# A change to a kernel

A Trainium2 kernel in raw Bass for eight cores. Each change is traced through the code before it is run; then its result is given, and at the end why.

## The inputs

From the reference program:

~~~python
D_MODEL = 1024
BATCH = 32
SEQ = 2048
DEPTH = 2
N_MIXERS = 2
N_MEM = 256
HG_HEADS = 8
HG_DK = D_MODEL // HG_HEADS
HG_DV = D_MODEL // HG_HEADS
D_MIX = HG_HEADS * HG_DV
HG_CHUNK = 16
CONV_WIDTH = 3
XA_HEADS = 4
XA_DH = 128
D_XA = XA_HEADS * XA_DH
D_IN = 4 * D_MIX + D_XA
D_CAT = D_MIX + D_XA
N_HGRN = (DEPTH + 1) // 2
N_CONV = DEPTH // 2
DN_ALPHA = (2 * DEPTH) ** 0.25
DN_BETA = (8 * DEPTH) ** -0.25
LN_EPS = 1e-5
RMS_EPS = 1e-5
kernel_name = "hgrn2_shortconv_memxattn_deepnorm_hybrid"
def setup_inputs(seed: int = 0) -> dict:
    key = jax.random.key(seed)
    ks = jax.random.split(key, 14)
    f32 = jnp.float32
    x = jax.random.normal(ks[0], (BATCH, SEQ, D_MODEL), f32)
    mem = jax.random.normal(ks[1], (BATCH, N_MEM, D_MODEL), f32)
    w_in = jax.random.normal(ks[2], (DEPTH, D_MODEL, D_IN), f32) * D_MODEL ** -0.5
    w_out = jax.random.normal(ks[3], (DEPTH, D_CAT, D_MODEL), f32) * (D_CAT ** -0.5 * DN_BETA)
    ln_g = 1.0 + 0.02 * jax.random.normal(ks[4], (DEPTH, D_MODEL), f32)
    ln_b = 0.02 * jax.random.normal(ks[5], (DEPTH, D_MODEL), f32)
    hgrn_lb_logits = 0.1 * jax.random.normal(ks[6], (N_HGRN + 1, D_MIX), f32)
    hgrn_norm_w = 1.0 + 0.02 * jax.random.normal(ks[7], (N_HGRN, HG_DV), f32)
    conv_w = jax.random.normal(ks[8], (N_CONV, CONV_WIDTH, D_MIX), f32) * CONV_WIDTH ** -0.5
    mem_ln_g = 1.0 + 0.02 * jax.random.normal(ks[9], (D_MODEL,), f32)
    mem_ln_b = 0.02 * jax.random.normal(ks[10], (D_MODEL,), f32)
    w_mem_kv = jax.random.normal(ks[11], (D_MODEL, 2 * D_XA), f32) * D_MODEL ** -0.5
    return {"x": x, "mem": mem, "w_in": w_in, "w_out": w_out, "ln_g": ln_g, "ln_b": ln_b,
            "hgrn_lb_logits": hgrn_lb_logits, "hgrn_norm_w": hgrn_norm_w, "conv_w": conv_w,
            "mem_ln_g": mem_ln_g, "mem_ln_b": mem_ln_b, "w_mem_kv": w_mem_kv}
~~~

## The kernel

This version passes the check below. Parts that the changes do not touch are left out, as marked.

~~~python
import numpy as np
from contextlib import ExitStack
import concourse.bass as bass
import concourse.mybir as mybir
from concourse.bass_utils import run_bass_kernel_spmd
F32 = mybir.dt.float32
BF16 = mybir.dt.bfloat16
AF = mybir.ActivationFunctionType
ALU = mybir.AluOpType
AX = mybir.AxisListType
D = 1024
DIN = 4608
# ... lines 13 to 19 left out
BANKS = "ABCDEFGH"
NRING = 12
NXR = 3
NSTAGE = 8
# ... lines 24 to 30 stand in the diff
        self.eng = eng
        self.met = {}
    def wait_ge(self, sem, value):
        if value > self.met.get(sem.name, 0):
            self.eng.wait_ge(sem, value)
            self.met[sem.name] = value
class Fills:
# ... lines 38 to 40 left out
    def next(self, bank, name):
        self.number[name] = self.count[bank]
        self.count[bank] += 1
# ... lines 44 to 46 left out
SEMS = (
    ["full_" + b for b in BANKS] + ["drained_" + b for b in BANKS]
    + [f"part{i}" for i in range(NRING)] + [f"back{i}" for i in range(NRING)]
    + [f"st_in{i}" for i in range(NSTAGE)] + [f"st_back{i}" for i in range(NSTAGE)]
    + ["cast_dve", "cast_act", "cast_pool"]
    + [f"wo{q}" for q in range(4)] + [f"wo_back{q}" for q in range(4)]
    + ["x_in0", "x_in1", "x_tr0", "x_tr1", "bf_gone0", "bf_gone1", "mem_tr"]
    + [f"{n}{i}" for n in ("res_in", "res_out") for i in range(NXR)]
    + ["lng0", "lng1", "lngm", "lbsub", "param", "lbl", "lbsig", "lbp", "ones", "cmask", "mhalf", "rmseps", "tmpf", "identf", "ident"]
    + ["lf", "en", "ed", "dgx", "scan", "rho", "dsub", "dgd", "carry", "ktb", "qtb", "k_tr", "ub", "state", "sq", "rs", "rg",
       "nmax", "xrec", "pn", "p_tr", "cv0", "cv1", "cv2", "cat1", "halo_in", "halo_out",
       "lnst", "lnag", "lneps", "lnrstd", "lnc", "lnout", "xbb"]
)
class Kernel:
    def __init__(self, nc, es, nseq, slen):
        self.nc, self.nseq, self.slen = nc, nseq, slen
        self.nsub = slen // ST
        self.nsb = nseq * self.nsub
        self.sem = {n: es.enter_context(nc.semaphore(n)) for n in SEMS}
        self.fills = Fills()
        self.schedule()
    def sb(self, es, name, shape, dt):
        return es.enter_context(self.nc.sbuf_tensor(name, list(shape), dt))
    def ps(self, es, name, shape, dt):
        return es.enter_context(self.nc.psum_tensor(name, list(shape), dt))
    def schedule(self):
        nsb = self.nsb
        self.steps = 8 * nsb + 17
        self.mems, self.mem_at, self.tiles, self.tile_at, self.kv_at = [], {}, [], {}, {}
# ... lines 76 to 85 left out
        self.mem_no = {(l, sb, h): m for m, (g, l, sb, h) in enumerate(self.mems)}
        self.tile_no = {(l, sb, tt): n for n, (g, l, sb, tt) in enumerate(self.tiles)}
        jobs = [(g, 0, n) for n, g in enumerate(MEM_STEPS[:2 * self.nseq])]
        jobs += [(t[0], 1, n) for n, t in enumerate(self.tiles)]
        self.jobs = sorted(jobs)
        self.job_at = {g: j for j, (g, kind, n) in enumerate(self.jobs)}
        self.job_of = {(kind, n): j for j, (g, kind, n) in enumerate(self.jobs)}
        self.bf_no = {}
        for j, (g, kind, n) in enumerate(self.jobs):
            if kind == 0 or self.tiles[n][1] == 0:
                self.bf_no[j] = len(self.bf_no)
        for q in range(self.nseq):
            self.kv_at[8 * self.nsub * q - 2 if q else 3] = q
        self.parts = []
        for g in range(self.steps):
            self.parts += [(g, key) for key in self.parts_of(g)]
        self.first = {}
        for n, (g, key) in enumerate(self.parts):
            self.first.setdefault(key, n)
# ... lines 105 to 107 left out
    def number_loads(self):
        self.part_value, self.back_value = {}, {}
        loads, backs = [0] * NRING, [0] * NRING
        for n, (g, key) in enumerate(self.parts):
            i = n % NRING
            if self.first[key] == n:
# ... lines 114 to 118 left out
    def plan_staging(self):
        start = {}
        for n, (g, key) in enumerate(self.parts):
            start.setdefault(g, n)
        plan = []
        for key, n in self.first.items():
            g = self.parts[n][0]
            late = 0
            if n >= NRING:
# ... lines 128 to 137 stand in the diff
        xs = [(-1, 0, 0, tt, "x") for tt in range(4)]
        plan = [xs[0], first[0]] + xs[1:] + first[1:] + rest
        self.items, self.cast_at, self.item_of_part, self.item_of_wo = [], {}, {}, {}
        counts = {"dve": 0, "act": 0, "pool": 0}
        last = [None] * NSTAGE
        uses = [0] * NSTAGE
        for f, (g, late, order, n, kind) in enumerate(plan):
            if kind == "x":
                eng = "act" if n % 2 else "dve"
            elif kind == "part":
                eng = "pool"
                self.item_of_part[n] = f
            else:
# ... lines 151 to 157 stand in the diff
            last[slot] = f
            self.cast_at.setdefault((g, late), []).append(f)
        self.cast_total = counts
    def parts_of(self, g):
# ... lines 162 to 167 left out
        if g in self.mem_at:
            _, l, sb, h = self.mems[self.mem_at[g]]
# ... lines 170 to 174 left out
        if g in self.kv_at:
            keys += [(2, 0, i) for i in range(8)]
        return keys
    def head(self, g):
        return g if 0 <= g < 8 * self.nsb else None
    def group(self, g):
        return g - 13 if 0 <= g - 13 < 8 * self.nsb else None
# ... lines 182 to 205 left out
def tiles(k, es):
# ... lines 207 to 215 left out
    k.ident = k.sb(es, "ident", [128, 128], BF16)
    k.memT = k.sb(es, "memT", [128, 8, 256], BF16)
    k.xTa = [k.sb(es, f"xTa{i}", [128, 8, ST], BF16) for i in range(2)]
    k.xTb = [k.sb(es, f"xTb{i}", [128, 8, ST], BF16) for i in range(2)]
# ... lines 220 to 223 left out
    k.xsb = [k.sb(es, f"xsb{i}", [128, D], BF16) for i in range(2)]
    k.xbb = [k.sb(es, f"xbb{i}", [128, D], BF16) for i in range(2)]
# ... lines 226 to 250 left out
    k.P = k.sb(es, "P", [128, 4, 256], BF16)
    k.PT = k.sb(es, "PT", [128, 8, 128], BF16)
# ... lines 253 to 257 left out
    k.bank = {b: k.ps(es, "p" + b, [128, ST], F32)[:] for b in "ABCFGH"}
    k.pS = k.ps(es, "pS", [128, 2, ST], F32)
    k.bank["D"] = k.pS[:, 0, :]
    k.bank["E"] = k.pS[:, 1, :]
    k.perm = [k.sb(es, f"perm{i}", [128, 1024], F32) for i in range(2)]
    rows = [k.xTb[i][:].rearrange("p k t -> p (k t)").bitcast(F32) for i in range(2)]
    k.stage = [k.perm[0][:], k.perm[1][:], k.KV[:, 1, :].bitcast(F32), k.memT[:].rearrange("p k t -> p (k t)").bitcast(F32),
               rows[0][:, 0:1024], rows[0][:, 1024:2048], rows[1][:, 0:1024], rows[1][:, 1024:2048]]
    k.xfirst = [k.xsb[0], k.xsb[1], k.xbb[0], k.xbb[1]]
def mem_keys(k, q, h):
    return k.KV[:, q % 2, h * 256:(h + 1) * 256]
def mem_values(k, q):
    return k.KV[:, q % 2, 1024:2048].rearrange("p (m j) -> p m j", m=2)
def stores_before(k, job):
    return sum(1 for j in range(job % NXR, job + 1, NXR) if k.jobs[j][1] == 1)
# ... lines 273 to 283 stand in the diff
    if kind == "x":
        return k.xfirst[n][:]
    if kind == "part":
        return k.ring[n % NRING][:].rearrange("p k j -> p (k j)")
# ... lines 288 to 290 left out
def wait_cast(k, q, f):
    kind, n, eng, value, slot, arrived, before = k.items[f]
    q.wait_ge(k.sem[f"st_in{slot}"], arrived)
    if kind == "part" and n >= NRING:
        b, name = k.part_fill[n - NRING]
        q.wait_ge(k.sem["full_" + b], k.fills[name])
        if n - NRING in k.back_value:
            q.wait_ge(k.sem[f"back{n % NRING}"], k.back_value[n - NRING])
# ... lines 299 to 301 left out
def tensor_program(k, pe):
    T, S, F = k.nc.tensor, k.sem, k.fills
    bank = k.bank
    part_no = [0]
    def open_bank(b, name):
        n = F.next(b, name)
        pe.wait_ge(S["drained_" + b], n)
        return bank[b]
    def next_part(b, name):
        n = part_no[0]
        part_no[0] += 1
        k.part_fill.append((b, name))
        if n in k.item_of_part:
            kind, _, eng, value = k.items[k.item_of_part[n]][:4]
            pe.wait_ge(S["cast_" + eng], value)
# ... lines 317 to 319 left out
    def project(b, name, xT):
        w = next_part(b, name)
        p = open_bank(b, name)
        for kc in range(8):
            mm = T.matmul(p, lhsT=w[:, kc, :], rhs=xT[:, kc, :], start=(kc == 0), stop=(kc == 7))
        mm.then_inc(S["full_" + b], 1)
    def hgrn_scores(u):
        pe.wait_ge(S["ktb"], u + 1)
        pe.wait_ge(S["qtb"], u + 1)
        p = open_bank("D", ("sc", u))
        for c in range(4):
            cs = slice(c * 128, (c + 1) * 128)
            mm = T.matmul(p[:, cs], lhsT=k.ktb[:, cs], rhs=k.qtb[u % 2][:, cs], start=True, stop=True)
        mm.then_inc(S["full_D"], 1)
    def key_transpose(u):
        p = open_bank("H", ("kt", u)).bitcast(BF16)
        pe.wait_ge(S["ktb"], u + 1)
        for c in range(4):
# ... lines 338 to 346 stand in the diff
            mm = T.transpose(out=p[:, kc, :], in_=k.xfirst[tt][:, kc * 128:(kc + 1) * 128], identity=k.ident[:])
        mm.then_inc(S["full_" + b], 1)
    def hgrn_states(u):
        if u < KEYS_PE:
            pe.wait_ge(S["drained_H"], F["kt", u])
        else:
            pe.wait_ge(S["k_tr"], 16 * (u - KEYS_PE + 1))
        pe.wait_ge(S["drained_A"], F["v", u])
        p = open_bank("E", ("ds", u))
        for c in range(4):
            cs = slice(c * 128, (c + 1) * 128)
            mm = T.matmul(p[:, cs], lhsT=k.ktok[:, c, :], rhs=k.vb[u % 2][:, cs], start=True, stop=True)
        mm.then_inc(S["full_E"], 1)
    def hgrn_v(u, xT):
        w = next_part("A", ("v", u))
        p = open_bank("A", ("v", u))
        for c in range(4):
            for kc in range(8):
                mm = T.matmul(p[:, c * 128:(c + 1) * 128], lhsT=xT[:, kc, c * 128:(c + 1) * 128], rhs=w[:, kc, :], start=(kc == 0), stop=(kc == 7))
        mm.then_inc(S["full_A"], 1)
    def hgrn_o(u):
        p = open_bank("G", ("o", u))
# ... lines 369 to 371 left out
        for c in range(4):
            cs = slice(c * 128, (c + 1) * 128)
            alone = fresh and c == 0
            mm = T.matmul(p[:, cs], lhsT=k.vb[u % 2][:, cs], rhs=k.Ab[:, cs], start=True, stop=alone)
            if not alone:
                mm = T.matmul(p[:, cs], lhsT=k.Ub[:, cs], rhs=k.qtb[u % 2][:, cs], start=False, stop=True)
        mm.then_inc(S["full_G"], 1)
    def hgrn_ss(u):
        p = open_bank("F", ("ss", u))
        pe.wait_ge(S["sq"], u + 1)
        T.matmul(p, lhsT=k.ones[:], rhs=k.sqb[:], start=True, stop=True).then_inc(S["full_F"], 1)
    def mem_scores(m):
        g, l, sb, h = k.mems[m]
        q = sb // k.nsub
        pe.wait_ge(S["drained_F"], F["q", m])
        pe.wait_ge(S["drained_H"], F["kv", q, 6])
        pe.wait_ge(S["drained_E"], F["kv", q, 7])
        for half, b in enumerate("DE"):
            p = open_bank(b, ("s", m, half))
            for t in range(2):
                ts = slice((2 * half + t) * 128, (2 * half + t + 1) * 128)
                mm = T.matmul(p[:, t * 256:(t + 1) * 256], lhsT=k.qx[:, ts], rhs=mem_keys(k, q, h), start=True, stop=True)
            mm.then_inc(S["full_" + b], 1)
# ... lines 395 to 402 stand in the diff
        mm.then_inc(S["full_H"], 1)
    def out_half(n, half):
        g, l, sb, tt = k.tiles[n]
        b = "BC"[half]
        p = open_bank(b, ("y", l, sb, tt, half))
        pe.wait_ge(S["drained_H"], F["pv", k.mem_no[l, sb, 3]])
# ... lines 409 to 412 left out
        loads = sum(1 for i in range(1, n + 1) if k.tiles[i][1] != k.tiles[i - 1][1])
        for j in range(12):
            if j % 6 == 0:
                if loads:
                    pe.wait_ge(S[f"wo{2 * half + j // 6}"], 16 * loads)
                else:
                    pe.wait_ge(S["cast_pool"], k.items[k.item_of_wo["wo0", 6 * half + 3 * (j // 6) + 2]][3])
            row = k.cat_row(l, sb, ROWS[j])[0]
# ... lines 421 to 427 stand in the diff
            p = open_bank(b, ("kv", q, i))
            if i < 4:
                for kc in range(8):
                    mm = T.matmul(p[:, 0:256], lhsT=w[:, kc, :], rhs=k.memT[:, kc, :], start=(kc == 0), stop=(kc == 7))
            else:
                for mc in range(2):
                    for kc in range(8):
                        mm = T.matmul(p[:, mc * 128:(mc + 1) * 128], lhsT=k.memT[:, kc, mc * 128:(mc + 1) * 128], rhs=w[:, kc, :], start=(kc == 0), stop=(kc == 7))
            mm.then_inc(S["full_" + b], 1)
    pe.wait_ge(S["ones"], 1)
    pe.wait_ge(S["ident"], 1)
# ... lines 439 to 445 stand in the diff
        if u is not None:
# ... lines 447 to 454 stand in the diff
            key_transpose(ub)
        if ub is not None:
            project("C", ("zg", ub), k.xTa[ub // 8 % 2])
            hgrn_scores(ub)
            hgrn_states(ub)
        if m is not None:
            l, sb = k.mems[m][1:3]
            if l == 1:
                for sem, value in rows_there(k, sb):
                    pe.wait_ge(sem, value)
# ... lines 465 to 472 stand in the diff
            mem_scores(m)
        if n is not None:
            out_half(n, 1)
        late = n is None and uc is not None
        if ub is not None and not late:
            hgrn_ss(ub)
        if mb is not None:
            mem_read(mb)
        if uc is not None:
            sb = uc // 8
            for sem, value in rows_there(k, sb):
                pe.wait_ge(sem, value)
            project("A", ("zb", uc), k.xTb[sb % 2])
            if ub is not None and late:
                hgrn_ss(ub)
            project("B", ("zc", uc), k.xTb[sb % 2])
            project("C", ("zs", uc), k.xTb[sb % 2])
            project("D", ("za", uc), k.xTb[sb % 2])
        if g in k.kv_at:
            keys_values(k.kv_at[g])
def scalar_program(k, act):
    A, S, F = k.nc.scalar, k.sem, k.fills
    bank = k.bank
    A.dma_start(out=k.lbl, in_=k.lbl_d[:, :, :]).then_inc(S["lbl"], 16)
    A.dma_start(out=k.convw[:], in_=k.cw_d[:, :, :]).then_inc(S["param"], 16)
    with k.nc.allow_non_contiguous_dma(reason="one value for each partition"):
        A.dma_start(out=k.normw, in_=k.nw_d[:, :]).then_inc(S["param"], 16)
    def forget(u):
        act.wait_ge(S["ktb"], u)
        act.wait_ge(S["full_A"], F["zf", u])
        A.activation(out=k.thf[:], in_=bank["A"], func=AF.Tanh, scale=0.5).then_inc(S["drained_A"], 1)
    def query(u):
        act.wait_ge(S["qtb"], u)
        act.wait_ge(S["full_B"], F["zq", u])
        A.activation(out=k.qf[:], in_=bank["B"], func=AF.Silu).then_inc(S["drained_B"], 1)
    def gate(u):
        if u >= 1:
            act.wait_ge(S["drained_G"], F["o", u - 1])
        act.wait_ge(S["full_C"], F["zg", u])
        A.activation(out=k.gf[:], in_=bank["C"], func=AF.Silu).then_inc(S["drained_C"], 1)
# ... lines 513 to 517 left out
    def values(u):
# ... lines 519 to 521 left out
        A.copy(out=k.vb[u % 2][:], in_=bank["A"]).then_inc(S["drained_A"], 1)
# ... lines 523 to 530 left out
    def squares(u):
        if u >= 1:
            act.wait_ge(S["full_F"], F["ss", u - 1])
        act.wait_ge(S["full_G"], F["o", u])
        A.activation(out=k.sqb[:], in_=bank["G"], func=AF.Square).then_inc(S["sq"], 1)
    def rms(u):
        act.wait_ge(S["rg"], u)
        act.wait_ge(S["full_F"], F["ss", u])
        A.activation(out=k.rs[:], in_=bank["F"], func=AF.Ln, scale=1.0 / 128.0, bias=k.rmseps).then_inc(S["drained_F"], 1)
        act.wait_ge(S["drained_F"], F["ss", u])
        A.activation(out=k.rs[:], in_=k.rs[:], func=AF.Exp, scale=-0.5).then_inc(S["rs"], 1)
    def mem_query(m):
        if m >= 1:
            act.wait_ge(S["full_E"], F["s", m - 1, 1])
# ... lines 545 to 551 stand in the diff
            b = "DE"[t // 2]
            e = A.activation(out=k.P[:, t, :], in_=bank[b][:, t % 2 * 256:(t % 2 + 1) * 256], func=AF.Exp, bias=k.nmax[:, t:t + 1], accum_out=k.xsum[:, t:t + 1])
            if t % 2 == 1:
                e.then_inc(S["drained_" + b], 1)
    def mem_row(m):
        g, l, sb, h = k.mems[m]
        out, prev = row_of(k, l, sb, 8 + h)
        if prev >= 0:
            act.wait_ge(S["full_C"], F["y", l, prev, 3, 1])
        act.wait_ge(S["full_H"], F["pv", m])
        A.copy(out=out, in_=bank["H"]).then_inc(S["drained_H"], 1)
    def conv_b(uc):
# ... lines 564 to 566 left out
        A.copy(out=k.bcp[:], in_=bank["A"]).then_inc(S["drained_A"], 1)
# ... lines 568 to 572 left out
    def conv_gate(uc):
        act.wait_ge(S["cat1"], uc)
        act.wait_ge(S["full_C"], F["zs", uc])
        A.activation(out=k.sg[:], in_=bank["C"], func=AF.Silu).then_inc(S["drained_C"], 1)
# ... lines 577 to 583 stand in the diff
        if q == 1:
            act.wait_ge(S["cast_pool"], k.cast_total["pool"])
            act.wait_ge(S["cast_dve"], k.cast_total["dve"])
        if q >= 2:
            last = k.mem_no[1, k.nsub * (q - 1) - 1, 3]
            act.wait_ge(S["full_E"], F["s", last, 1])
            act.wait_ge(S["full_H"], F["pv", last])
        for i in range(8):
            b = "HE"[i % 2]
            act.wait_ge(S["full_" + b], F["kv", q, i])
            if i < 4:
                A.copy(out=mem_keys(k, q, i), in_=bank[b][:, 0:256]).then_inc(S["drained_" + b], 1)
            else:
                h = i - 4
                A.copy(out=mem_values(k, q)[:, :, h * 128:(h + 1) * 128], in_=bank[b][:, 0:256].rearrange("p (m j) -> p m j", m=2)).then_inc(S["drained_" + b], 1)
    def casts(g, late):
        for f in k.cast_at.get((g, late), ()):
            kind, n, eng, value, slot = k.items[f][:5]
            if eng == "act":
                wait_cast(k, act, f)
# ... lines 604 to 610 stand in the diff
    x_columns(3)
    act.wait_ge(S["lbsub"], 1)
    A.activation(out=k.lbp[:, 2, :], in_=k.lbp[:, 2, :], func=AF.Tanh, scale=0.5).then_inc(S["lbsig"], 1)
    act.wait_ge(S["lbp"], 3)
    act.wait_ge(S["rmseps"], 1)
    act.wait_ge(S["param"], 32)
    for g in range(k.steps):
        u, ub, uc = k.head(g), k.head(g - 1), k.group(g)
        m, mb, before = k.mem_at.get(g), k.mem_at.get(g - 1), k.job_at.get(g - 1)
# ... lines 620 to 628 left out
        if before in k.bf_no:
            bf_rows(before)
# ... lines 631 to 641 left out
        if mb is not None:
            mem_row(mb)
# ... lines 644 to 653 left out
def vector_program(k, dve):
    V, S, F = k.nc.vector, k.sem, k.fills
    bank = k.bank
# ... lines 657 to 661 left out
        V.tensor_tensor(out=k.Ab[:].rearrange("p (c t) -> p c t", c=4), in0=bank["D"].rearrange("p (c t) -> p c t", c=4),
                        in1=k.cmask[:].unsqueeze(1).to_broadcast([128, 4, 128]), op=ALU.mult).then_inc(S["drained_D"], 1)
    def states(u):
# ... lines 665 to 671 left out
        for c in range(4):
# ... lines 673 to 675 left out
            if fresh and c == 0:
                dve.wait_ge(S["full_E"], F["ds", u])
                V.tensor_copy(W[:], bank["E"][:, cs]).then_inc(S["state"], 1)
# ... lines 679 to 683 left out
            V.scalar_tensor_tensor(out=W[:], in0=W[:], scalar=dg[:, 4 + c:5 + c], in1=bank["E"][:, cs], op0=ALU.mult, op1=ALU.add).then_inc(S["state" if c < 3 else "drained_E"], 1)
    def scan(u):
# ... lines 686 to 689 left out
        V.tensor_tensor_scan(out=k.Bt[:], data0=onesb, data1=k.lf[:], initial=0.0, op0=ALU.mult, op1=ALU.add).then_inc(S["scan"], 1)
        dve.wait_ge(S["scan"], u + 1)
        V.tensor_copy(k.rho[:, h, 1:5], B3[:, :, 64]).then_inc(S["rho"], 1)
        dve.wait_ge(S["rho"], u + 1)
        V.tensor_tensor(out=k.lf[:].rearrange("p (c t) -> p c t", c=4), in0=B3,
                        in1=k.rho[:, h, 1:5].unsqueeze(2).to_broadcast([128, 4, 128]), op=ALU.subtract).then_inc(S["dsub"], 1)
        V.tensor_tensor(out=k.dg[u % 2][:, 0:4], in0=k.rho[:, h, 1:5], in1=k.rho[:, h, 0:4], op=ALU.subtract).then_inc(S["dgd"], 1)
        dve.wait_ge(S["dgd"], u + 1)
        V.tensor_tensor(out=k.rho[:, h, 0:1], in0=k.rho[:, h, 4:5], in1=k.Bt[:, ST - 1:ST], op=ALU.subtract).then_inc(S["carry"], 1)
    def keys(u):
        h = u % 8
        if u >= 1:
            if u - 1 < KEYS_PE:
                dve.wait_ge(S["full_H"], F["kt", u - 1])
            else:
                dve.wait_ge(S["k_tr"], 16 * (u - KEYS_PE))
            dve.wait_ge(S["full_D"], F["sc", u - 1])
        dve.wait_ge(S["en"], u + 1)
        V.scalar_tensor_tensor(out=k.ktb[:], in0=k.thf[:], scalar=-1.0, in1=k.En[:], op0=ALU.add, op1=ALU.mult).then_inc(S["ktb"], 1)
# ... lines 709 to 712 left out
        V.scalar_tensor_tensor(out=k.qtb[u % 2][:], in0=k.qf[:], scalar=k.lbp[:, 2, h:h + 1], in1=k.lf[:], op0=ALU.mult, op1=ALU.mult).then_inc(S["qtb"], 1)
    def mem_max(m):
# ... lines 715 to 718 left out
        V.tensor_reduce(out=k.nmax[:], in_=k.pS[:].rearrange("p b (t j) -> p (b t) j", t=2), axis=AX.X, op=ALU.max, negate=True).then_inc(S["nmax"], 1)
    def mem_recip(m):
        dve.wait_ge(S["pn"], m)
        dve.wait_ge(S["drained_E"], F["s", m, 1])
        V.reciprocal(out=k.xrec[:], in_=k.xsum[:]).then_inc(S["xrec"], 1)
    def residual(job, half):
        g, l, sb, tt = tile_of(k, job)
# ... lines 726 to 728 left out
        dve.wait_ge(S["full_" + b], F["y", l, sb, tt, half])
        V.scalar_tensor_tensor(out=xr[:, hs], in0=xr[:, hs], scalar=ALPHA, in1=bank[b], op0=ALU.mult, op1=ALU.add).then_inc(S["drained_" + b], 1)
    def ln_stats(job, half):
# ... lines 732 to 734 left out
        else:
            g, l, sb, tt = t
            b = "BC"[half]
            dve.wait_ge(S["drained_" + b], F["y", l, sb, tt, half])
        V.bn_stats(out=k.lnst[job % 2][:, half, :], in_=k.xr[job % NXR][:, half * 512:(half + 1) * 512]).then_inc(S["lnst"], 1)
# ... lines 740 to 746 left out
    def ln_center(job):
        mv, xr = k.lnmv[job % 2], k.xr[job % NXR]
        dve.wait_ge(S["lnst"], 2 * job + 2)
        V.bn_aggr(out=mv[:, 0:2], in_=k.lnst[job % 2][:].rearrange("p a b -> p (a b)")).then_inc(S["lnag"], 1)
        dve.wait_ge(S["lnag"], job + 1)
        V.tensor_scalar(out=mv[:, 1:2], in0=mv[:, 1:2], scalar1=LN_EPS, scalar2=None, op0=ALU.add).then_inc(S["lneps"], 1)
        gam = ln_params(job)[0]
        V.scalar_tensor_tensor(out=xr[:], in0=xr[:], scalar=mv[:, 0:1], in1=gam[:], op0=ALU.subtract, op1=ALU.mult).then_inc(S["lnc"], 1)
    def ln_out(job):
# ... lines 756 to 759 left out
        V.scalar_tensor_tensor(out=xr[:], in0=xr[:], scalar=mv[:, 2:3], in1=bet[:], op0=ALU.mult, op1=ALU.add).then_inc(S["lnout"], 1)
    def hgrn_out(u):
        out, prev = row_of(k, 0, u // 8, u % 8)
        if prev >= 0:
            dve.wait_ge(S["full_C"], F["y", 0, prev, 3, 1])
        dve.wait_ge(S["full_G"], F["o", u])
        dve.wait_ge(S["rg"], u + 1)
        V.scalar_tensor_tensor(out=out, in0=bank["G"], scalar=k.normw, in1=k.gf[:], op0=ALU.mult, op1=ALU.mult).then_inc(S["drained_G"], 1)
    def conv_product(uc):
# ... lines 769 to 773 left out
        V.tensor_tensor(out=k.ubuf[:, 2:ST + 2], in0=bank["B"], in1=k.bcp[:], op=ALU.mult).then_inc(S["drained_B"], 1)
    def conv_taps(uc):
# ... lines 776 to 778 left out
        V.scalar_tensor_tensor(out=k.cv[:], in0=k.ubuf[:, 1:ST + 1], scalar=k.convw[:, 1, c:c + 1], in1=k.cv[:], op0=ALU.mult, op1=ALU.add).then_inc(S["cv1"], 1)
        dve.wait_ge(S["cv1"], uc + 1)
        V.scalar_tensor_tensor(out=k.cv[:], in0=k.ubuf[:, 0:ST], scalar=k.convw[:, 0, c:c + 1], in1=k.cv[:], op0=ALU.mult, op1=ALU.add).then_inc(S["cv2"], 1)
    def conv_out(uc):
# ... lines 783 to 785 left out
        V.tensor_tensor(out=k.sg[:], in0=bank["D"], in1=k.sg[:], op=ALU.mult).then_inc(S["drained_D"], 1)
        if prev >= 0:
            dve.wait_ge(S["full_C"], F["y", 1, prev, 3, 1])
        dve.wait_ge(S["drained_D"], F["za", uc])
        dve.wait_ge(S["cv2"], uc + 1)
        V.tensor_tensor(out=out, in0=k.sg[:], in1=k.cv[:], op=ALU.mult).then_inc(S["cat1"], 1)
    def casts(g, late):
        for f in k.cast_at.get((g, late), ()):
            kind, n, eng, value, slot = k.items[f][:5]
            if eng == "dve":
                wait_cast(k, dve, f)
# ... lines 797 to 809 stand in the diff
    dve.wait_ge(S["lbl"], 16)
    V.tensor_tensor(out=k.lbp[:, 2, :], in0=k.lbl[:, 0, :], in1=k.lbl[:, 1, :], op=ALU.subtract).then_inc(S["lbsub"], 1)
    dve.wait_ge(S["lbsig"], 1)
    V.tensor_scalar(out=k.lbp[:, 0, :], in0=k.lbp[:, 2, :], scalar1=-0.25, scalar2=0.25, op0=ALU.mult, op1=ALU.add).then_inc(S["lbp"], 1)
    dve.wait_ge(S["lbp"], 1)
    V.tensor_scalar(out=k.lbp[:, 1, :], in0=k.lbp[:, 0, :], scalar1=-1.0, scalar2=1.0, op0=ALU.mult, op1=ALU.add).then_inc(S["lbp"], 1)
    V.tensor_scalar(out=k.lbp[:, 2, :], in0=k.lbp[:, 0, :], scalar1=-1.0, scalar2=None, op0=ALU.mult).then_inc(S["lbp"], 1)
    dve.wait_ge(S["lbp"], 3)
    dve.wait_ge(S["ones"], 1)
    dve.wait_ge(S["cmask"], 1)
# ... lines 820 to 826 stand in the diff
        if ub is not None:
            mask_scores(ub)
            states(ub)
# ... lines 830 to 839 stand in the diff
            residual(job, 1)
        if job is not None:
            ln_stats(job, 1)
# ... lines 843 to 850 left out
            conv_product(uc)
            conv_taps(uc)
            conv_out(uc)
# ... lines 854 to 864 stand in the diff
        if uc // 8 % k.nsub == 0:
            P.memset(k.ubuf[:, 0:2], 0.0).then_inc(S["halo_in"], 1)
        else:
            pool.wait_ge(S["halo_out"], uc - 7)
            P.tensor_copy(k.ubuf[:, 0:2], k.halo[:, uc % 8, :]).then_inc(S["halo_in"], 1)
    def halo_out(uc):
        pool.wait_ge(S["drained_B"], F["zc", uc])
        P.tensor_copy(k.halo[:, uc % 8, :], k.ubuf[:, ST:ST + 2]).then_inc(S["halo_out"], 1)
    def rstd(job):
        mv = k.lnmv[job % 2]
        pool.wait_ge(S["lneps"], job + 1)
        P.tensor_tensor(out=mv[:, 2:3], in0=mv[:, 1:2], in1=k.mhalf, op=ALU.pow).then_inc(S["lnrstd"], 1)
    def rms_gate(u):
        pool.wait_ge(S["drained_C"], F["zg", u])
        pool.wait_ge(S["rs"], u + 1)
        P.tensor_tensor(out=k.gf[:], in0=k.gf[:], in1=k.rs[:], op=ALU.mult).then_inc(S["rg"], 1)
    def mem_norm(m):
        pool.wait_ge(S["xrec"], m + 1)
        for t in range(4):
            e = P.tensor_scalar(out=k.P[:, t, :], in0=k.P[:, t, :], scalar1=k.xrec[:, t:t + 1], scalar2=1.0, op0=ALU.mult, op1=ALU.mult)
        e.then_inc(S["pn"], 1)
    def store(job):
        t = tile_of(k, job)
        if t is None:
            return
        g, l, sb, tt = t
        pool.wait_ge(S["lnout"], job + 1)
        dst = (k.x1_d, k.y_d)[l]
        P.dma_start(out=dst[sb * ST + tt * 128:sb * ST + (tt + 1) * 128, :], in_=k.xr[job % NXR][:]).then_inc(S[f"res_out{job % NXR}"], 16)
    def casts(g, late):
        for f in k.cast_at.get((g, late), ()):
            kind, n, eng, value, slot = k.items[f][:5]
            if eng == "pool":
                wait_cast(k, pool, f)
                P.tensor_copy(cast_target(k, kind, n, slot), k.stage[slot]).then_inc(S["cast_pool"], 1)
    P.memset(k.tmpf, 1.0).then_inc(S["tmpf"], 1)
    pool.wait_ge(S["tmpf"], 1)
    P.affine_select(out=k.cv[:, 0:128], in_=k.tmpf, pattern=[[-1, 128]], compare_op=ALU.is_equal, fill=0.0, base=0, channel_multiplier=1).then_inc(S["identf"], 1)
    pool.wait_ge(S["identf"], 1)
    P.tensor_copy(k.ident[:], k.cv[:, 0:128]).then_inc(S["ident"], 1)
    P.affine_select(out=k.cmask[:], in_=k.tmpf, pattern=[[1, 128]], compare_op=ALU.is_ge, fill=0.0, base=0, channel_multiplier=-1).then_inc(S["cmask"], 1)
    P.memset(k.rmseps, RMS_EPS).then_inc(S["rmseps"], 1)
    P.memset(k.mhalf, -0.5).then_inc(S["mhalf"], 1)
    P.memset(k.rho[:], 0.0)
    P.tensor_copy(k.ones[:], k.tmpf).then_inc(S["ones"], 1)
    pool.wait_ge(S["mhalf"], 1)
    casts(-1, 0)
# ... lines 912 to 919 stand in the diff
            halo_in(uc)
        if job is not None:
            rstd(job)
        if ub is not None:
            rms_gate(ub)
        if m is not None:
            mem_norm(m)
        if job is not None:
# ... lines 928 to 935 stand in the diff
        pool.wait_ge(S[f"res_out{i}"], 16 * stores_before(k, last))
def sync_program(k, sp):
    Y, S, F = k.nc.sync, k.sem, k.fills
    def load_part(n):
        if n >= len(k.parts) or n in k.item_of_part:
            return
        l, c, a = key = k.parts[n][1]
        first = k.first[key]
        b, name = k.part_fill[n - NRING]
        sp.wait_ge(S["full_" + b], F[name])
        if n - NRING in k.back_value:
            sp.wait_ge(S[f"back{n % NRING}"], k.back_value[n - NRING])
        sp.wait_ge(S[f"back{first % NRING}"], k.back_value[first])
# ... lines 949 to 953 left out
    def stage():
        while staged[0] < len(k.items):
            kind, n, eng, value, slot, arrived, before = k.items[staged[0]]
            if before is not None and before not in handled:
                return
            if before is not None and k.items[before][0] == "wo1":
                sp.wait_ge(S[f"st_back{slot}"], 16 * (1 + sum(1 for i in k.items[:before] if i[0] == "wo1" and i[4] == slot)))
            if slot == 3 and before is None:
                if 0 not in passes:
                    return
                sp.wait_ge(S["full_H"], F["kv", 0, 6])
                sp.wait_ge(S["full_E"], F["kv", 0, 7])
# ... lines 966 to 974 left out
    def write_back(g, late):
        handled.update(leaving)
        leaving.clear()
        stage()
        for f in k.cast_at.get((g, late), ()):
            kind, n, eng, value, slot = k.items[f][:5]
            sp.wait_ge(S["cast_" + eng], value)
            if kind == "part":
                l, c, a = k.parts[n][1]
                dst = k.wkvB[a, :, :] if l == 2 else k.winB[l, c, a, :, :]
                Y.dma_start(out=dst, in_=k.ring[n % NRING][:].rearrange("p k j -> p (k j)")).then_inc(S[f"back{n % NRING}"], 16)
            if kind == "wo1":
                Y.dma_start(out=k.woutB[1, n // 3, :, n % 3 * 1024:(n % 3 + 1) * 1024], in_=k.stage[slot].bitcast(BF16)[:, 0:1024]).then_inc(S[f"st_back{slot}"], 16)
            (leaving if kind == "wo1" else handled).add(f)
            stage()
    def load_wo(l, q, after):
        b = "BC"[q // 2]
        g, pl, sb, tt = k.tiles[after]
        sp.wait_ge(S["full_" + b], F["y", pl, sb, tt, q // 2])
        sp.wait_ge(S[f"wo_back{q}"], 16)
        if l == 1:
            for slot in range(4):
                sp.wait_ge(S[f"st_back{slot}"], 16 * sum(1 for i in k.items if i[0] == "wo1" and i[4] == slot))
        Y.dma_start(out=k.wo[q][:].rearrange("p k j -> p (k j)"), in_=k.woutB[l, q, :, :]).then_inc(S[f"wo{q}"], 16)
    def x_transpose(sb, tt):
        n = 4 * (sb - 1) + tt
        if sb >= 2:
            sp.wait_ge(S["full_F"], F["q", k.mem_no[0, sb - 2, 3]])
            sp.wait_ge(S["full_C"], F["zg", 8 * (sb - 2) + 7])
        sp.wait_ge(S[f"x_in{tt % 2}"], 16 * (n // 2 + 1))
        Y.dma_start_transpose(out=k.xTa[sb % 2][:, :, tt * 128:(tt + 1) * 128], in_=k.xsb[tt % 2][:]).then_inc(S[f"x_tr{tt % 2}"], 16)
    def key_transpose(u):
        if u >= 1:
            sp.wait_ge(S["full_E"], F["ds", u - 1])
        sp.wait_ge(S["ktb"], u + 1)
        if u == KEYS_PE:
            sp.wait_ge(S["drained_H"], F["kt", u - 1])
        Y.dma_start_transpose(out=k.ktok[:], in_=k.ktb[:]).then_inc(S["k_tr"], 16)
# ... lines 1013 to 1018 stand in the diff
        t = tile_of(k, job)
        if job >= NXR:
            before = job - NXR
            bt = tile_of(k, before)
            if before in k.bf_no:
                sp.wait_ge(S["xbb"], k.bf_no[before] + 1)
            if bt is not None:
                sp.wait_ge(S[f"res_out{before % NXR}"], 16 * stores_before(k, before))
        if t is None:
            i = k.jobs[job][2]
            src = k.mem_d[i * 128:(i + 1) * 128, :]
        else:
            g, l, sb, tt = t
            if l == 1:
                done = k.job_of[1, k.tile_no[0, sb, tt]]
                sp.wait_ge(S[f"res_out{done % NXR}"], 16 * stores_before(k, done))
            src = (k.x_d, k.x1_d)[l][sb * ST + tt * 128:sb * ST + (tt + 1) * 128, :]
        Y.dma_start(out=k.xr[job % NXR][:], in_=src).then_inc(S[f"res_in{job % NXR}"], 16)
    def rows_away(job):
        x = k.bf_no[job]
        t = tile_of(k, job)
        sp.wait_ge(S["xbb"], x + 1)
        if t is None:
            i = k.jobs[job][2]
            Y.dma_start(out=k.memn_d[i * 128:(i + 1) * 128, :], in_=k.xbb[x % 2][:]).then_inc(S[f"bf_gone{x % 2}"], 16)
            return
        g, l, sb, tt = t
        if sb >= 2:
            last = 8 * (sb - 2) + 7
            sp.wait_ge(S["full_D"], F["za", last])
            sp.wait_ge(S["full_F"], F["q", k.mem_no[1, sb - 2, 3]])
        Y.dma_start_transpose(out=k.xTb[sb % 2][:, :, tt * 128:(tt + 1) * 128], in_=k.xbb[x % 2][:]).then_inc(S[f"bf_gone{x % 2}"], 16)
    def mem_transpose(q):
        if q >= 1:
# ... lines 1053 to 1059 stand in the diff
    load_rows(0)
    Y.dma_start(out=k.lng[1][:], in_=k.mg_d[0:1, :].partition_broadcast(128)).then_inc(S["lngm"], 16)
    Y.dma_start(out=k.lnb[1][:], in_=k.mb_d[0:1, :].partition_broadcast(128)).then_inc(S["lngm"], 16)
    write_back(-1, 0)
# ... lines 1064 to 1068 left out
            reloaded[0] += 1
    for g in range(k.steps):
        u, ub, uc = k.head(g), k.head(g - 1), k.group(g)
        m, n, before = k.mem_at.get(g), k.tile_at.get(g), k.job_at.get(g - 1)
# ... lines 1073 to 1086 stand in the diff
            for q in range(2, 4):
                load_wo(k.tiles[n + 1][1], q, n)
# ... lines 1089 to 1101 stand in the diff
            Y.dma_start(out=k.lnb[0][:], in_=k.lnb_d[0:1, :].partition_broadcast(128)).then_inc(S["lng0"], 16)
# ... lines 1103 to 1110 stand in the diff
            Y.dma_start(out=k.lng[1][:], in_=k.lng_d[1:2, :].partition_broadcast(128)).then_inc(S["lng1"], 16)
            Y.dma_start(out=k.lnb[1][:], in_=k.lnb_d[1:2, :].partition_broadcast(128)).then_inc(S["lng1"], 16)
def build(nseq, slen):
    nc = bass.Bass("TRN2", target_bir_lowering=False)
    with ExitStack() as es:
        k = Kernel(nc, es, nseq, slen)
        pe, act, dve, pool, sp = (Queue(e) for e in (nc.tensor, nc.scalar, nc.vector, nc.gpsimd, nc.sync))
# ... lines 1118 to 1123 left out
        sync_program(k, sp)
# ... lines 1125 to 1140 left out
def kernel(**inputs):
    x = np.ascontiguousarray(np.asarray(inputs["x"], dtype=np.float32))
    mem = np.ascontiguousarray(np.asarray(inputs["mem"], dtype=np.float32))
    Bt, S, _ = x.shape
    nseq = Bt // NCORES
    key = (nseq, S)
    if key not in _NC_CACHE:
        _NC_CACHE[key] = build(nseq, S)
    nc = _NC_CACHE[key]
# ... lines 1150 to 1170 left out
~~~

## The check

Each version is built for the chip and then run in the instruction-level simulator with its race detector on. The run must end, and the outputs must be finite and agree with the reference within bounds. A version can fail by a data race, a semaphore race, a deadlock, NaN or inf, wrong values, a read of memory that it has not written, or a refusal by the build. The simulator fills memory that was never written with NaN and refuses most reads of bytes that still belong to an earlier tile.

## Change 1, to the kernel above

~~~diff
--- before.py
+++ after.py
@@ -24,7 +24,8 @@
 TABLE_LOG = "natural_log_exp_and_others"
 TABLE_SILU = "silu_and_others"
 MEM_STEPS = (0, 1, 7, 8, 13, 14, 15, 16)
-KEYS_PE = 20
+BY_PE = 21
+KEYS_PE = BY_PE - 1
 ROWS = (8, 9, 10, 11, 0, 1, 2, 3, 4, 5, 6, 7)
 class Queue:
     def __init__(self, eng):
@@ -128,10 +129,12 @@
                 gp = self.parts[n - NRING][0]
                 front = (gp in range(8 * self.nsb)) * 3 + (gp >= 1) + (gp in self.mem_at)
                 late = int(gp == g - 1 and n - NRING - start[gp] >= front)
+            if g > 12:
+                late = int(key[:2] != (1, 8))
             plan.append((g - 1, late, 0, n, "part"))
         for i in range(12):
             plan.append((7 + i // 6, 1, 1, i, "wo0"))
-            plan.append((16 + i // 3, 1, 1, i, "wo1"))
+            plan.append((9 + i // 3, 1, 1, i, "wo1"))
         plan.sort()
         first = [p for p in plan if p[0] < 0]
         rest = [p for p in plan if p[0] >= 0]
@@ -151,7 +154,7 @@
                 eng = "pool"
                 self.item_of_wo[kind, n] = f
             counts[eng] += 1
-            slots = (0, 1, 2, 4, 5, 6, 7) if g < 7 else (0, 1, 2, 3, 6, 7) if g < 16 else (0, 1, 2, 3)
+            slots = (0, 1, 2, 4, 5, 6, 7) if g < 7 else (0, 1, 2, 3, 6, 7) if g < 18 else (0, 1, 2, 3)
             slot = min(slots, key=lambda i: -1 if last[i] is None else last[i])
             uses[slot] += 1
             self.items.append((kind, n, eng, counts[eng], slot, 16 * uses[slot], last[slot]))
@@ -273,11 +276,34 @@
 def tile_of(k, job):
     g, kind, n = k.jobs[job]
     return k.tiles[n] if kind == 1 else None
-def bf_gone(k, job):
+def by_pe(k, job):
+    return k.jobs[job][0] + 1 < BY_PE and (k.jobs[job][1] == 1 or k.jobs[job][2] < 2)
+def rows_read(k, job):
+    if by_pe(k, job):
+        return k.sem["full_H"], k.fills["yt", job]
     x = k.bf_no[job]
-    return k.sem[f"bf_gone{x % 2}"], 16 * (x // 2 + 1)
+    same = [j for j, no in k.bf_no.items() if no % 2 == x % 2 and no <= x and not by_pe(k, j)]
+    return k.sem[f"bf_gone{x % 2}"], 16 * len(same)
 def rows_there(k, sb):
-    return [bf_gone(k, k.job_of[1, k.tile_no[0, sb, tt]]) for tt in range(4)]
+    jobs = [k.job_of[1, k.tile_no[0, sb, tt]] for tt in range(4)]
+    return [(k.sem["drained_H"], k.fills["yt", job]) if by_pe(k, job) else rows_read(k, job) for job in jobs]
+def x_step(sb, tt):
+    return 8 * (sb - 1) + 2 + tt
+def x_read(k, sb, tt):
+    if x_step(sb, tt) < BY_PE:
+        return k.sem["full_H"], k.fills["xt", sb, tt]
+    before = [(b, t) for b in range(1, sb + 1) for t in range(tt % 2, 4, 2) if (b, t) <= (sb, tt) and x_step(b, t) >= BY_PE]
+    return k.sem[f"x_tr{tt % 2}"], 16 * len(before)
+def x_there(k, sb):
+    return [(k.sem["drained_H"], k.fills["xt", sb, tt]) if x_step(sb, tt) < BY_PE else x_read(k, sb, tt) for tt in range(4)]
+def mem_by_pe(k, m):
+    return k.mems[m][0] + 1 < BY_PE
+def p_read(k, m):
+    if mem_by_pe(k, m):
+        return k.sem["full_H"], k.fills["pt", m]
+    return k.sem["p_tr"], 16 * (m + 1 - sum(1 for i in range(m) if mem_by_pe(k, i)))
+def wait_slots(k, q, slots):
+    q.wait_ge(k.sem["cast_pool"], max(i[3] for i in k.items if i[4] in slots and i[2] == "pool"))
 def wo_piece(k, i):
     return k.wo[i // 3][:].rearrange("p k j -> p (k j)")[:, i % 3 * 1024:(i % 3 + 1) * 1024]
 def cast_target(k, kind, n, slot):
@@ -338,9 +364,14 @@
             cs = slice(c * 128, (c + 1) * 128)
             mm = T.transpose(out=p[:, cs], in_=k.ktb[:, cs], identity=k.ident[:])
         mm.then_inc(S["full_H"], 1)
+    def transpose_rows(name, x):
+        p = open_bank("H", name).bitcast(BF16).rearrange("p (k t) -> p k t", k=8)
+        for kc in range(8):
+            mm = T.transpose(out=p[:, kc, :], in_=x[:, kc * 128:(kc + 1) * 128], identity=k.ident[:])
+        mm.then_inc(S["full_H"], 1)
     def x_transpose(tt):
         b = "EFGH"[tt]
-        p = open_bank(b, ("xt", tt)).bitcast(BF16).rearrange("p (k t) -> p k t", k=8)
+        p = open_bank(b, ("xt", 0, tt)).bitcast(BF16).rearrange("p (k t) -> p k t", k=8)
         kind, _, eng, value = k.items[tt + (tt > 0)][:4]
         pe.wait_ge(S["cast_" + eng], value)
         for kc in range(8):
@@ -395,8 +426,11 @@
     def mem_read(m):
         g, l, sb, h = k.mems[m]
         q = sb // k.nsub
+        if mem_by_pe(k, m):
+            pe.wait_ge(S["drained_H"], F["pt", m])
+        else:
+            pe.wait_ge(*p_read(k, m))
         p = open_bank("H", ("pv", m))
-        pe.wait_ge(S["p_tr"], 16 * (m + 1))
         PT = k.PT[:].rearrange("p (t m) j -> p m t j", m=2)
         for mc in range(2):
             mm = T.matmul(p, lhsT=mem_values(k, q)[:, mc, h * 128:(h + 1) * 128], rhs=PT[:, mc], start=(mc == 0), stop=(mc == 1))
@@ -421,7 +455,11 @@
             mm = T.matmul(p, lhsT=k.cat[:, row, tt * 128:(tt + 1) * 128], rhs=k.wo[2 * half + j // 6][:, j % 6, :], start=(j == 0), stop=(j == 11))
         mm.then_inc(S["full_" + b], 1)
     def keys_values(q):
-        pe.wait_ge(S["mem_tr"], 16 * (q + 1))
+        if q == 0:
+            for i in range(2):
+                pe.wait_ge(S["drained_H"], F["yt", k.job_of[0, i]])
+        else:
+            pe.wait_ge(S["mem_tr"], 16 * q)
         for i in range(8):
             b = "HE"[i % 2]
             w = next_part(b, ("kv", q, i))
@@ -439,7 +477,7 @@
     for tt in range(4):
         x_transpose(tt)
     for tt in range(4):
-        pe.wait_ge(S["drained_" + "EFGH"[tt]], F["xt", tt])
+        pe.wait_ge(S["drained_" + "EFGH"[tt]], F["xt", 0, tt])
     for g in range(k.steps):
         u, ub, uc = k.head(g), k.head(g - 1), k.group(g)
         m, mb, n = k.mem_at.get(g), k.mem_at.get(g - 1), k.tile_at.get(g)
@@ -447,8 +485,8 @@
             sb = u // 8
             xT = k.xTa[sb % 2]
             if sb >= 1:
-                pe.wait_ge(S["x_tr0"], 32 * sb)
-                pe.wait_ge(S["x_tr1"], 32 * sb)
+                for sem, value in x_there(k, sb):
+                    pe.wait_ge(sem, value)
             project("A", ("zf", u), xT)
             project("B", ("zq", u), xT)
         if ub is not None and ub < KEYS_PE:
@@ -465,8 +503,19 @@
             project("F", ("q", m), (k.xTa, k.xTb)[l][sb % 2])
         if u is not None:
             hgrn_v(u, xT)
+            sb, tt = u // 8 + 1, u % 8 - 2
+            if 0 <= tt < 4 and sb < k.nsb and g < BY_PE:
+                pe.wait_ge(S[f"x_in{tt % 2}"], 16 * ((4 * (sb - 1) + tt) // 2 + 1))
+                transpose_rows(("xt", sb, tt), k.xsb[tt % 2])
         if n is not None:
             out_half(n, 0)
+        before = k.job_at.get(g - 1)
+        if before in k.bf_no and by_pe(k, before):
+            pe.wait_ge(S["xbb"], k.bf_no[before] + 1)
+            transpose_rows(("yt", before), k.xbb[k.bf_no[before] % 2])
+        if mb is not None and mem_by_pe(k, mb):
+            pe.wait_ge(S["pn"], mb + 1)
+            transpose_rows(("pt", mb), k.P[:].rearrange("p t j -> p (t j)"))
         if ub is not None:
             hgrn_o(ub)
         if m is not None:
@@ -545,7 +594,8 @@
         act.wait_ge(S["full_F"], F["q", m])
         A.activation(out=k.qx[:], in_=bank["F"], func=AF.Copy, scale=XA_SCALE).then_inc(S["drained_F"], 1)
     def mem_exp(m):
-        act.wait_ge(S["p_tr"], 16 * m)
+        if m >= 1:
+            act.wait_ge(*p_read(k, m - 1))
         act.wait_ge(S["xrec"], m)
         act.wait_ge(S["nmax"], m + 1)
         for t in range(4):
@@ -577,7 +627,7 @@
     def bf_rows(job):
         x = k.bf_no[job]
         if x >= 2:
-            act.wait_ge(S[f"bf_gone{x % 2}"], 16 * (x // 2))
+            act.wait_ge(*rows_read(k, [j for j, no in k.bf_no.items() if no == x - 2][0]))
         act.wait_ge(S["lnout"], job + 1)
         A.copy(out=k.xbb[x % 2][:], in_=k.xr[job % NXR][:]).then_inc(S["xbb"], 1)
     def keys_values(q):
@@ -604,7 +654,7 @@
                 A.copy(out=cast_target(k, kind, n, slot), in_=k.stage[slot]).then_inc(S["cast_act"], 1)
     def x_columns(tt):
         b = "EFGH"[tt]
-        act.wait_ge(S["full_" + b], F["xt", tt])
+        act.wait_ge(S["full_" + b], F["xt", 0, tt])
         A.copy(out=k.xTa[0][:, :, tt * 128:(tt + 1) * 128], in_=bank[b].bitcast(BF16).rearrange("p (k t) -> p k t", k=8)).then_inc(S["drained_" + b], 1)
     casts(-1, 0)
     x_columns(1)
@@ -797,13 +847,35 @@
                 V.tensor_copy(cast_target(k, kind, n, slot), k.stage[slot]).then_inc(S["cast_dve"], 1)
     def x_columns(tt):
         b = "EFGH"[tt]
-        dve.wait_ge(S["full_" + b], F["xt", tt])
+        dve.wait_ge(S["full_" + b], F["xt", 0, tt])
         V.tensor_copy(k.xTa[0][:, :, tt * 128:(tt + 1) * 128], bank[b].bitcast(BF16).rearrange("p (k t) -> p k t", k=8)).then_inc(S["drained_" + b], 1)
     def key_columns(u):
         if u >= 1:
             dve.wait_ge(S["full_E"], F["ds", u - 1])
         dve.wait_ge(S["full_H"], F["kt", u])
         V.tensor_copy(k.ktok[:].rearrange("p c j -> p (c j)"), bank["H"].bitcast(BF16)[:, 0:ST]).then_inc(S["drained_H"], 1)
+    def columns(name, out):
+        dve.wait_ge(S["full_H"], F[name])
+        V.tensor_copy(out, bank["H"].bitcast(BF16).rearrange("p (k t) -> p k t", k=8)).then_inc(S["drained_H"], 1)
+    def next_x_columns(sb, tt):
+        if sb >= 2:
+            dve.wait_ge(S["full_F"], F["q", k.mem_no[0, sb - 2, 3]])
+            dve.wait_ge(S["full_C"], F["zg", 8 * (sb - 2) + 7])
+        columns(("xt", sb, tt), k.xTa[sb % 2][:, :, tt * 128:(tt + 1) * 128])
+    def row_columns(job):
+        t = tile_of(k, job)
+        if t is None:
+            i = k.jobs[job][2]
+            columns(("yt", job), k.memT[:, :, i * 128:(i + 1) * 128])
+            return
+        g, l, sb, tt = t
+        if sb < 2:
+            wait_slots(k, dve, (4 + 2 * sb, 5 + 2 * sb))
+        columns(("yt", job), k.xTb[sb % 2][:, :, tt * 128:(tt + 1) * 128])
+    def p_columns(m):
+        if m >= 1:
+            dve.wait_ge(S["full_H"], F["pv", m - 1])
+        columns(("pt", m), k.PT[:])
     casts(-1, 0)
     x_columns(0)
     x_columns(2)
@@ -820,7 +892,7 @@
     dve.wait_ge(S["param"], 32)
     for g in range(k.steps):
         u, ub, uc = k.head(g), k.head(g - 1), k.group(g)
-        m, job = k.mem_at.get(g), k.job_at.get(g)
+        m, mb, job, before = k.mem_at.get(g), k.mem_at.get(g - 1), k.job_at.get(g), k.job_at.get(g - 1)
         tile = job is not None and tile_of(k, job) is not None
         if ub is not None and ub < KEYS_PE:
             key_columns(ub)
@@ -830,10 +902,21 @@
         if u is not None:
             scan(u)
             keys(u)
+            sb, tt = u // 8 + 1, u % 8 - 2
+            if 0 <= tt < 4 and sb < k.nsb and g < BY_PE:
+                next_x_columns(sb, tt)
+        if before in k.bf_no and by_pe(k, before) and not tile:
+            row_columns(before)
+        if mb is not None and mem_by_pe(k, mb) and not tile:
+            p_columns(mb)
         if m is not None:
             mem_max(m)
         if tile:
             residual(job, 0)
+            if before in k.bf_no and by_pe(k, before):
+                row_columns(before)
+            if mb is not None and mem_by_pe(k, mb):
+                p_columns(mb)
         if job is not None:
             ln_stats(job, 0)
         if tile:
@@ -854,11 +937,10 @@
 def pool_program(k, pool):
     P, S, F = k.nc.gpsimd, k.sem, k.fills
     def load_x(sb, tt):
-        n = 4 * (sb - 1) + tt
-        if n < 2:
-            b = "EFGH"[tt]
-            pool.wait_ge(S["full_" + b], F["xt", tt])
-        pool.wait_ge(S[f"x_tr{tt % 2}"], 16 * (n // 2))
+        if (sb, tt) in ((1, 0), (1, 1)):
+            pool.wait_ge(S["full_" + "EFGH"[tt]], F["xt", 0, tt])
+        else:
+            pool.wait_ge(*(x_read(k, sb, tt - 2) if tt >= 2 else x_read(k, sb - 1, tt + 2)))
         P.dma_start(out=k.xsb[tt % 2][:], in_=k.x_d[sb * ST + tt * 128:sb * ST + (tt + 1) * 128, :]).then_inc(S[f"x_in{tt % 2}"], 16)
     def halo_in(uc):
         pool.wait_ge(S["cv2"], uc)
@@ -912,8 +994,7 @@
     for g in range(k.steps):
         u, ub, uc = k.head(g), k.head(g - 1), k.group(g)
         m, job = k.mem_at.get(g), k.job_at.get(g)
-        if g < 12:
-            casts(g, 0)
+        casts(g, 0)
         if u is not None and 1 <= u % 8 <= 4 and u // 8 + 1 < k.nsb:
             load_x(u // 8 + 1, u % 8 - 1)
         if uc is not None:
@@ -928,8 +1009,6 @@
             store(job)
         if uc is not None:
             halo_out(uc)
-        if g >= 12:
-            casts(g, 0)
         casts(g, 1)
     for i in range(NXR):
         last = max(j for j in range(len(k.jobs)) if j % NXR == i)
@@ -1013,6 +1092,8 @@
     def p_transpose(m):
         if m >= 1:
             sp.wait_ge(S["full_H"], F["pv", m - 1])
+            if mem_by_pe(k, m - 1):
+                sp.wait_ge(S["drained_H"], F["pt", m - 1])
         sp.wait_ge(S["pn"], m + 1)
         Y.dma_start_transpose(out=k.PT[:], in_=k.P[:].rearrange("p t j -> p (t j)")).then_inc(S["p_tr"], 16)
     def load_rows(job):
@@ -1053,7 +1134,7 @@
             sp.wait_ge(S["full_H"], F["kv", q - 1, 6])
             sp.wait_ge(S["full_E"], F["kv", q - 1, 7])
         for i in range(2):
-            sp.wait_ge(*bf_gone(k, k.job_of[0, 2 * q + i]))
+            sp.wait_ge(*rows_read(k, k.job_of[0, 2 * q + i]))
         Y.dma_start_transpose(out=k.memT[:], in_=k.memn_d[q * NMEM:(q + 1) * NMEM, :]).then_inc(S["mem_tr"], 16)
     passes = set()
     stage()
@@ -1073,14 +1154,16 @@
         if g < 12:
             write_back(g, 0)
         loads(2 * (u is not None) + (ub is not None))
-        if u is not None and 2 <= u % 8 <= 5 and u // 8 + 1 < k.nsb:
+        if u is not None and 2 <= u % 8 <= 5 and u // 8 + 1 < k.nsb and g >= BY_PE:
             x_transpose(u // 8 + 1, u % 8 - 2)
         loads((m is not None) + (u is not None))
         if n is not None and n + 1 < len(k.tiles) and k.tiles[n + 1][1] != k.tiles[n][1]:
             for q in range(2):
                 load_wo(k.tiles[n + 1][1], q, n)
-        if before in k.bf_no:
+        if before in k.bf_no and not by_pe(k, before):
             rows_away(before)
+        if g >= 12:
+            write_back(g, 0)
         if u is not None and u >= KEYS_PE:
             key_transpose(u)
         if n is not None and n + 1 < len(k.tiles) and k.tiles[n + 1][1] != k.tiles[n][1]:
@@ -1089,13 +1172,13 @@
         if g + 1 in k.job_at:
             load_rows(k.job_at[g + 1])
         loads(2 * (uc is not None))
-        if m is not None:
+        if m is not None and not mem_by_pe(k, m):
             p_transpose(m)
         loads(2 * (uc is not None))
         if g in k.kv_at:
             loads(8)
             passes.add(k.kv_at[g])
-        if g + 1 in k.kv_at:
+        if k.kv_at.get(g + 1):
             mem_transpose(k.kv_at[g + 1])
         if g == 1:
             Y.dma_start(out=k.lng[0][:], in_=k.lng_d[0:1, :].partition_broadcast(128)).then_inc(S["lng0"], 16)
@@ -1103,8 +1186,6 @@
         if 12 <= g < 16:
             sp.wait_ge(S["cast_pool"], k.items[k.item_of_wo["wo0", 3 * (g - 12) + 2]][3])
             Y.dma_start(out=k.woutB[0, g - 12, :, :], in_=k.wo[g - 12][:].rearrange("p k j -> p (k j)")).then_inc(S[f"wo_back{g - 12}"], 16)
-        if g >= 12:
-            write_back(g, 0)
         write_back(g, 1)
         if g == last_mem + 1:
             sp.wait_ge(S["lnout"], k.job_at[last_mem] + 1)
~~~

### Trace

**Step 1. Hunks in order.**
- `BY_PE = 21`, `KEYS_PE = BY_PE - 1`: still 20.
- `plan_staging`: `late` for parts with g > 12; wo1 moves from steps 16–19 to 9–12; slots 6 and 7 (`xTb[1]`) stay usable up to g = 17.
- Helpers `by_pe`, `rows_read`, `rows_there`, `x_read`, `x_there`, `mem_by_pe`, `p_read`, `wait_slots`: they choose `full_H`/`drained_H` or a DMA semaphore.
- PE: `transpose_rows` into bank H under names xt, yt, pt; `mem_read` and `keys_values` waits altered.
- ACT: `mem_exp`, `bf_rows` waits altered.
- DVE: `columns`, `next_x_columns`, `row_columns`, `p_columns` drain H into `xTa`, `xTb`/`memT`, `PT`; the loop places them.
- Pool: `load_x` waits altered; `casts(g, 0)` always first.
- SP: DMA transposes skipped for the early steps; `write_back(g, 0)` moved earlier.

**Step 2. Staging.** Is wo1 data in slot 6 or 7 overwritten by `row_columns` before its write-back? `wait_slots` waits only for `cast_pool`. The parts for conv heads are first used from step 13 on, four per step, so plan steps 12 to 17 give about 24 later items over six slots, and slots 6 and 7 rotate on to part items. Before such a reuse SP runs `sp.wait_ge(S[f"st_back{slot}"], ...)`, the load raises `st_in`, and the pool cast waits on that. The maximum in `wait_slots` then covers the write-back transitively. Slots 4 and 5 end before g = 7.

**Step 3. Row counts.** One job stands at each step. MEM_STEPS gives 0, 1, 7, 8, 13–16. Step 5 derives tiles of sb 0 at 9–12. So `bf_no` 0, 1 are by PE, 2, 3 by DMA, 4–7 by PE, 8–11 by DMA. `rows_read` for no 8 counts {2, 8}, giving 32, which equals the increments of `bf_gone0`. `bf_rows` for x = 2 waits `full_H` of yt job 0, so PE has read `xbb[0]`.

**Step 4. memT, x and operands.** Jobs 0 and 1 are transposed at steps 1 and 2, `keys_values(0)` at step 3 waits `drained_H` of both, and for q ≥ 1 `mem_tr` counts 16·q because `k.kv_at.get(g + 1)` is falsy for q = 0. For x, steps 10–13 (sb 1) and 18–20 (sb 2, tt 0–2) use PE; tt = 3 at step 21 uses SP, and `x_read` counts that as the first DMA on `x_tr1`, 16. A [128, 8, 128] bf16 transpose output is 2048 bytes, one bank, the unit-step form that the Trainium skill's PSUM page calls safe. DVE reads bf16 from PSUM, which that page allows.

**Step 5. Where tiles and mems lie.** `schedule` is left out in part, so the steps come from printed lines. `steps = 8 * nsb + 17`; conv heads are `g - 13`, the last at 8·nsb + 12, so layer-1 tiles of the last block end at steps +13 to +16. By the period of 8, layer-1 tiles of sb 0 stand at 21–24. Layer-0 tiles of sb 0 must be finished for zb at step 13 and follow MEM_STEPS 7, 8, so they are 9–12; those of sb 1 are 17–20, just after 13–16.

For mems, `out_half` waits on pv of head 3, issued one step after the mem and late in PE's step. Tile step 21 therefore needs the layer-1 sb-0 mems by 19; `rows_there` for sb 0 makes them start at 14 or later. Tile step 17 needs the layer-0 sb-1 mems by 15. With one mem per step and eight mems per eight steps in the steady state, every residue is taken; the natural placement is 12–15 and then 16–19. So steps 17 and 18 each carry a mem.

**Step 6. Order on bank H, ordinary step.** PE fills kt, xt, yt, pt, pv. DVE drains kt, xt, yt, pt in the same order, and ACT drains pv. At g = 13 the job is a mem row, `tile` is False, and DVE runs `row_columns`, `p_columns` and only then `mem_max`. PE can open each fill. This step runs.

**Step 7. Order at a tile step, g = 18.** Can PE reach `mem_scores(m)`? Here job 18 is a tile, `before` is job 17 with 17 + 1 < 21, so yt is on PE; mb is the mem of step 17, also below 21, so pt is on PE.

PE, in order: `out_half(n, 0)`; `transpose_rows(("yt", before), ...)`; `transpose_rows(("pt", mb), ...)`; `hgrn_o(ub)`; `mem_scores(m)`. The pt call runs `open_bank("H", name)`, whose `pe.wait_ge(S["drained_" + b], n)` counts every earlier H fill, yt included. So PE stops at pt until DVE has drained yt.

DVE, in order: `next_x_columns` (xt, sb 2, tt 0), then both `not tile` branches are skipped, then
`if m is not None: mem_max(m)`, then `if tile: residual(job, 0)` followed by `row_columns(before)`.
`mem_max(m)` reduces all of `k.pS`, banks D and E, which `mem_scores(m)` writes; its wait lines are left out, but any correct read must wait until `mem_scores(m)` has filled both, fill ("s", m). That fill comes on PE after pt.

So PE waits for `drained_H` from `row_columns(17)`, which is behind `mem_max(m)` on DVE; DVE waits for `full_E` from `mem_scores(m)`, which is behind pt on PE. Both streams are taken in program order, and no other engine drains yt. The cycle closes.

**Step 8. Does anything break the cycle?** With only yt or only pt in a tile step, PE fills once and goes on to `mem_scores`, so steps 10–12 get through: 10 and 11 would have no mem before them, and step 12 has a mem but no mb. At 18 all four are present. `Queue.met` only drops waits already satisfied, and the yt count is new. Steps 19 and 20 have the same form, but 18 is met first.

**Step 9. Other places.** `p_transpose` for the first DMA mem waits `drained_H` of pt for the previous one, which orders the `PT` writes. `p_read` counts 16 for the first DMA mem. `load_x` for tt ≥ 2 reads `x_read(sb, tt - 2)`, a fill or a DMA transpose of an earlier step. `casts(g, 0)` first on Pool waits only for fills of parts twelve back, early in that PE step.

**Step 10. Weighing.** No data hazard was found ahead of step 18. The cycle among pt, yt, `mem_max` and `mem_scores` depends on no timing, only on tiles and mems at 17 and 18, which the hidden schedule lines would have to contradict. The forecast is a hang at step 18.

Verdict before the run: it deadlocks (chance of passing: 13 in 100).

### Result

The version deadlocked.

~~~text
DeadlockException: Deadlock detected!
simulate(): machine quiescent with 5 timeline(s) still parked — deadlock:
  Core 0: ACT waits for PE, PE waits for ACT.
  Core 0: ACT is stuck at I-24383 (EventSemaphore, just before kernel.py:584): full_G (Sem106) is 18 and must be >= 19. PE I-2728 (Matmult, kernel.py:408) would add 1, but comes 19 instructions after I-2709, where PE is stuck; 110 more instructions would add to it.
  Core 0: PE is stuck at I-2709 (EventSemaphore, just before kernel.py:370): drained_H (Sem115) is 56 and must be >= 57. ACT I-24398 (TensorCopy, kernel.py:612) would add 1, but comes 15 instructions after I-24383, where ACT is stuck; 140 more instructions would add to it.
  Core 0: DVE is stuck at I-30987 (EventSemaphore, just before kernel.py:769): full_D (Sem103) is 33 and must be >= 34. PE I-2731 (Matmult, kernel.py:424) would add 1, but comes 22 instructions after I-2709, where PE is stuck; 350 more instructions would add to it.
  Core 0: SP is stuck at I-42573 (EventSemaphore, just before kernel.py:1029): full_B (Sem101) is 30 and must be >= 31. PE I-2772 (Matmult, kernel.py:350) would add 1, but comes 63 instructions after I-2709, where PE is stuck; 353 more instructions would add to it.
  Core 0: PL is stuck at I-39956 (EventSemaphore, just before kernel.py:958): lneps (Sem224) is 13 and must be >= 14. DVE I-31010 (TensorScalarPtr, kernel.py:802) would add 1, but comes 23 instructions after I-30987, where DVE is stuck; 122 more instructions would add to it.
~~~

## Trying a fix

Step 7 found it: PE's drained_H 57 is the pt open at step 18, needing the yt drain in DVE's row_columns. DVE's full_D 34 is mem_max, placed ahead; its producer mem_scores follows pt on PE. ACT's full_G 19 waits behind the same pt.

~~~diff
--- before.py
+++ after.py
@@ -906,7 +906,7 @@
             if 0 <= tt < 4 and sb < k.nsb and g < BY_PE:
                 next_x_columns(sb, tt)
-        if before in k.bf_no and by_pe(k, before) and not tile:
+        if before in k.bf_no and by_pe(k, before):
             row_columns(before)
-        if mb is not None and mem_by_pe(k, mb) and not tile:
+        if mb is not None and mem_by_pe(k, mb):
             p_columns(mb)
         if m is not None:
@@ -914,8 +914,4 @@
         if tile:
             residual(job, 0)
-            if before in k.bf_no and by_pe(k, before):
-                row_columns(before)
-            if mb is not None and mem_by_pe(k, mb):
-                p_columns(mb)
         if job is not None:
             ln_stats(job, 0)
~~~

DVE now drains yt and pt before mem_max in tile steps as in the others, matching PE's order of xt, yt, pt, mem_scores. The drains need only out_half(n, 0) before them on PE, which mem_max already depended on, and no count changes. Steps 19 and 20 are covered too. The risk is a second fault after step 18, such as a race at the handover to DMA at step 21. Chance of passing: 76 in 100.

The patched version passed the check.

The passing run confirms that draining yt and pt before `mem_max` cures the hang; the patched version was not run on a chip. At tile steps `residual(job, 0)` now waits behind those drains. The forecast's "need only out_half(n, 0) before them on PE" is false: yt also waits for `S["xbb"]` and pt for `S["pn"]`. The waits of `mem_max` are left out, but the message's kernel.py:769 falls on its `tensor_reduce`, by the printed line numbers and the shift of 50 lines in the diff. No run tested the two hunks apart.

## Why change 1 failed

The rule comes from the code: each queue meets its waits in order, and `open_bank` waits for every earlier fill of the bank to be drained. Before the change these transposes were DMAs at step 18, so no drain of bank H that PE needs before `mem_scores(m)` stood behind `mem_max`. A chip would hang too; the Trainium skill's hang page names unsatisfiable semaphore waits as a usual cause.

The trace in hindsight. The forecast before the change was run was right, with the right cause; step 7 decided it.
- Step 3, "One job stands at each step": steps 2 to 6 have none. Step 7's "job 18" and "job 17" are therefore jobs 13 and 12, as the waited `lneps` of 14 agrees.
- Step 4, "steps 10–13 (sb 1) and 18–20 (sb 2": `x_step` gives sb 1 at 2–5, sb 2 at 10–13, sb 3 at 18–20. Step 7's "sb 2, tt 0" is sb 3.
- Step 9, "waits only for fills": `wait_cast` also waits on `st_in` and `back`.
- Step 1, "they choose": `wait_slots` chooses neither; it waits on `cast_pool`, as step 2 says.
- Step 7, "DVE waits for `full_E`": the message shows DVE stopped at `full_D`, which the same `mem_scores(m)` raises, so the cycle is unchanged.

The message pairs PE with ACT and names the copy in `mem_row`, but that copy drains a later pv. The drain owed is DVE's. Bank H had 1 first xt, 18 kt, 9 later xt, 4 kv, 7 yt, 9 pt and 9 pv, 57 fills with the last yt undrained.

Step 5 placed the mems by inference over left-out lines, and step 7 guessed the left-out `mem_max` waits. The counts bear both out: bank D had 18 sc, 5 za and 10 s, 33 fills, so ten mems were scored before step 18 and another stood there.

To carry over. When one step gains two fills of a single PSUM bank, check that the draining engine empties the first before any wait on work that the filling engine issues after the second, in every branch of the loop.
